# A change to a kernel

A Trainium2 kernel in raw Bass. Each change is traced through the code before it is run; then its result is given, and at the end why.

## The inputs

From the reference program:

~~~python
D_MODEL = 1024
BATCH = 1
SEQ = 512
DEPTH = 1
N_GROUPS = 4
GROUP_WIDTH = D_MODEL // N_GROUPS
HEAD_DIM = 64
GROUP_HEADS = GROUP_WIDTH // HEAD_DIM
CONV_CH = GROUP_WIDTH
CONV_WIDTH = 3
NSA_HEADS = GROUP_HEADS
CMP_LEN = 32
CMP_STRIDE = 16
SLC_LEN = 64
N_SLC = 16
WINDOW = 512
CMP_HIDDEN = GROUP_WIDTH
MLA_HEADS = GROUP_HEADS
Q_LORA = 3 * GROUP_WIDTH // 4
KV_LORA = GROUP_WIDTH // 2
NOPE_DIM = HEAD_DIM
ROPE_DIM = HEAD_DIM // 2
V_DIM = HEAD_DIM
ROPE_THETA = 10000.0
SB_HEADS = GROUP_HEADS
N_BUCKETS = 32
MAX_DISTANCE = 128
D_FF = 4 * D_MODEL
Q_BLOCK = 128
EPS = 1e-6
A_SIZES = [CONV_CH] * 3
NSA_SIZES = [NSA_HEADS * HEAD_DIM] + [HEAD_DIM] * 6 + [3 * NSA_HEADS]
MLA_SIZES = [Q_LORA, KV_LORA, ROPE_DIM]
SB_SIZES = [SB_HEADS * HEAD_DIM] * 3
IN_SIZES = A_SIZES + NSA_SIZES + MLA_SIZES + SB_SIZES
IN_COLS = sum(IN_SIZES)
f32 = jnp.float32
RET_HEADS = 4
RET_DK = 128
RET_DV = 256
RET_CHUNK = 128
GLA_HEADS = 4
GLA_DK = 128
GLA_DV = 256
GLA_RANK = 16
def setup_inputs(seed=0):
    out = dict(first_inputs(seed))
    for name, value in second_inputs(seed + 1).items():
        if name != "x":
            out[name + "_2"] = value
    return out
def setup_inputs(seed=0):
    import zlib
    import numpy as np
    out = dict(_drawn_inputs(seed))
    spreads = {}
    factors = {'conv_b': 3.803,
     'nsa_q_norm': 7.627,
     'nsa_k_norm': 7.966,
     'mla_q_a_norm': 5.567,
     'mla_kv_norm': 3.912,
     'mla_q_norm': 6.123,
     'mla_k_norm': 5.59,
     'norm2_w': 2.71,
     'ret_norm_w_2': 28.0,
     'ret_norm_b_2': 64.0,
     'gla_b_alpha_2': 13.322,
     'gla_norm_w_2': 27.656,
     'attn_sinks_2': 45.512,
     'rel_bias': 3.444,
     'out_norm_w': 3.502,
     'norm_mix_pre_2': 4.314,
     'norm_mix_post_2': 8.0,
     'norm_ffn_pre_2': 7.184,
     'norm_ffn_post_2': 8.0}
    for name, (base, spread) in spreads.items():
        noise = np.random.default_rng([zlib.crc32(name.encode()), seed]).standard_normal(out[name].shape)
        drawn = base * np.exp(spread * noise) if base else spread * noise
        out[name] = __import__('jax').numpy.asarray(drawn.astype(out[name].dtype))
    for name, factor in factors.items():
        out[name] = (out[name] * factor).astype(out[name].dtype)
    return out
~~~

## The kernel

This version passes the check below. Parts that the changes do not touch are left out, as marked.

~~~python
from contextlib import ExitStack
import numpy as np
import concourse.bass as bass
from concourse import mybir
ALU = mybir.AluOpType
ACT = mybir.ActivationFunctionType
F32 = mybir.dt.float32
F32R = mybir.dt.float32r
AX = mybir.AxisListType.X
P = 128
T = 512
NT = T // P
D = 1024
KD = D // P
# ... lines 15 to 17 left out
CMP_LEN, CMP_STRIDE = 32, 16
N_CMP = (T - CMP_LEN) // CMP_STRIDE + 1
NH = 4
HD = 64
N_BUCKETS = 32
# ... lines 23 to 29 left out
RAW = 3
# ... lines 31 to 44 left out
def plan():
# ... lines 46 to 49 left out
    def fm(name, src="h"):
        lin(name, "fm", 1, src)
    def together(names, src="h"):
# ... lines 53 to 55 left out
        ends = order[first:]
        del order[first:]
        return (lambda k0, k1: ("fmk", tuple(names), src, k0, k1)), ends
    def quarters(name, src="h"):
        def quarter(k):
            if k == 0:
                held.extend(together([name], src))
            order.append(held[0](k, k + 2))
            if k + 2 == KD:
                order.extend(held[1])
        held = []
        return [lambda k=k: quarter(k) for k in range(0, KD, 2)]
# ... lines 68 to 71 left out
    def attention(pairs):
        n, steps = len(pairs), []
        for i in range(n + 2):
            for lag, stage in ((0, "att_scores"), (0, "att_norm"), (1, "att_turn"), (2, "att_pv")):
                if 0 <= i - lag < n:
# ... lines 77 to 86 stand in the diff
            put(step)
    def put(step):
        if callable(step):
            step()
        else:
            order.append(step)
    def F(name, src="h"):
        return lambda: fm(name, src)
    def run(steps):
        for step in steps:
            put(step)
    def down(name, nk, key):
        slots[name] = (sum(n for _, n in slots.values()), KD * nk // 8)
        for o in range(KD):
# ... lines 101 to 116 stand in the diff
    filler = []
    for h in range(NH):
# ... lines 119 to 127 stand in the diff
    order.append(("x_again", 0))
    tiles = [(pair, kt) for pair in range(2) for kt in reversed(range(NT))]
    sbs = []
    for n in range(len(tiles) + 2):
        if n < len(tiles):
            sbs.append(("sb_scores",) + tiles[n])
# ... lines 134 to 142 left out
    mixed += sbs[4:5] + sqs(("y", 0), 2) + sbs[5:6] + [("norm", ("y", 0))] + sqs(("y", 1), 2) + sbs[6:7]
    mixed += [("y_out", 0), ("norm", ("y", 1))] + sbs[7:8] + [("y_out", 1)] + sbs[8:cut]
    weave(attention([halves("mla", pair, qt) for pair in range(2) for qt in range(NT)]), mixed)
    run(sbs[cut:cut + 1] + sqs(("y", 2), 2) + sbs[cut + 1:cut + 3] + [("norm", ("y", 2))] + sbs[cut + 3:cut + 4] +
# ... lines 147 to 153 stand in the diff
    part, ends = together([("up1", 0, 0)])
    run([("use_h", "n2"), part(0, KD), ("norm", "n2")] + ends)
    for half in range(2):
        for c in range(half == 0, HALF1):
# ... lines 158 to 168 left out
    part, ends = together([("rq", 0), ("rk", 0), ("rq", 1)])
# ... lines 170 to 180 left out
    run(steps[:1] + sqs(("ret", 3), 2) + steps[1:2] + [("norm", ("ret", 3)), ("ret_out", 3), F("ga"), F(("gq", 0))] +
        steps[2:] + tm(("gv", 0), 4, 512) + [F(("gk", 0)), ("gla_decay", 0), ("gla_scale", 0)])
    for h in range(4):
        nxt = (("gq", h + 1), ("gk", h + 1)) if h < 3 else (("gate", 1, 0), ("wq", 0))
# ... lines 185 to 190 stand in the diff
        run(sqs(("gla", h), 2) + [F(nxt[1]), ("norm", ("gla", h))])
# ... lines 192 to 197 stand in the diff
        filler[4 * at:4 * at] = quarters(("wq", c))
    weave(attention([tuple(("swa", c, hf, qt) for hf in range(2)) for c in range(8) for qt in range(NT)]), filler)
    run(branch(2, [("swa_split", 0)]))
    for c in range(KD):
        run([F(("wout2", c), "m"), ("sq", "post", c)])
# ... lines 203 to 206 left out
    part, ends = together([("fg", 0, 0), ("fu", 0, 0), ("fg", 0, 1)])
# ... lines 208 to 221 left out
RING = {i: n % SPL for n, i in enumerate(SPLIT)}
# ... lines 223 to 225 left out
for n, step in enumerate(ORDER):
    if step[0] in ("tm", "cmp_up") or step[0] == "fm" and step[1] not in TOGETHER:
# ... lines 228 to 238 left out
UNNORMED = ("n1", "n2", "fpre")
FIRST_LOADS = 2
U_WEIGHT = {"n1": "norm1", "n2": "norm2", "fpre": "fpre"}
SEMAPHORES = """x_in0 x_in1 x_in2 x_in3 x_back ones_set r_cols mask_in mixer_in kv_in ksw_in kr_in zeros table_out sq_pe const_in wqb_in misc_in late_in alibi_in alibi_s bias_in y_out
# ... lines 243 to 249 stand in the diff
        self.at = {}
        self.n = {}
        self.sem = {}
    def did(self, name, *key, by=1):
        self.n[name] = self.n.get(name, 0) + by
        assert (name, key) not in self.at, (name, key)
        self.at[(name, key)] = self.n[name]
        return self.sem[name], by
# ... lines 258 to 265 left out
def _program(ctx, nc, a, known):
    C = Counts(known)
    did, after = C.did, C.after
# ... lines 269 to 277 left out
    def sb(name, shape, dt=F32):
        return ctx.enter_context(nc.sbuf_tensor(name, shape, dt))
    bank = [ctx.enter_context(nc.psum_tensor(f"bank{b}", [P, 512], F32)) for b in range(8)]
    x_sb = sb("x_sb", [P, KD, T])
    h_hi, h_lo = sb("h_hi", [P, KD, T], F32R), sb("h_lo", [P, KD, T], F32R)
# ... lines 283 to 288 stand in the diff
    sq_sum = sb("sq_sum", [P, T])
    rstd_t = sb("rstd_t", [P, 3, T])
    tmp = sb("tmp", [P, 2, T])
    attention_only = ExitStack()
# ... lines 293 to 300 stand in the diff
        return area.enter_context(nc.sbuf_tensor(name, shape, dt))
    ones64 = sa("ones64", [P, P])
# ... lines 303 to 311 stand in the diff
    wvb = sa("wvb", [P, NH * HD])
    rope_c, rope_s = sa("rope_c", [QKD, T]), sa("rope_s", [QKD, T])
    sbm = sa("sbm", [P, 3, P])
    part = ExitStack()
    def sp_(name, shape, dt=F32):
# ... lines 317 to 323 stand in the diff
             sp_("u_raw2", [P, 1024])[:]]
    mla_first = ExitStack()
    def sm_(name, shape, dt=F32):
        return mla_first.enter_context(nc.sbuf_tensor(name, shape, dt))
    kv_raw = sm_("kv_raw", [P, 2, T])
    sm_("up to mq", [P, 640 + 1024 - 1024])
    cb_t = sm_("cb_t", [N_CMP, NH, T])
# ... lines 331 to 336 left out
    mq = sp_("mq", [P, NH, T])
    nsa = ExitStack()
    def sn(name, shape, dt=F32):
        return nsa.enter_context(nc.sbuf_tensor(name, shape, dt))
    onehot = sn("onehot", [N_BUCKETS + 1, 640 + 1024])
# ... lines 342 to 347 stand in the diff
    cmp_hv = sn("cmp_hv", [P, 2, NH, 32])
    cmp_vt = sn("cmp_vt_t", [P, NH, HD])
    cmp_p = sn("cmp_p", [P, NT, NH, 32])
    cmp_s = sn("cmp_s_t", [P, 4, NT, NH])
    tab = sn("tab", [NH, 640 + 1024])
# ... lines 353 to 364 left out
    merged = sa("merged_t", [P, KD, T])
    sig = sa("sig", [P, 2, T])
    mixers = ExitStack()
    o_hl = [mixers.enter_context(nc.sbuf_tensor(n, [P, KD, T], F32R)) for n in ("o_hi", "o_lo")]
    inner = ExitStack()
    def si(name, shape, dt=F32):
        return inner.enter_context(nc.sbuf_tensor(name, shape, dt))
# ... lines 372 to 376 left out
    def sg(name, shape, dt=F32):
        return fp.enter_context(nc.sbuf_tensor(name, shape, dt))
# ... lines 379 to 408 left out
    last_t = [sig2[:, 0], sig2[:, 1], sig_g[:, 0], sig_g[:, 1]]
# ... lines 410 to 419 left out
    def full(name):
        b, k = tenants[name]
        return C.sem[f"bank_full{b}"], k + 1
# ... lines 423 to 427 left out
    def ps(name):
        return bank[tenants[name][0]]
# ... lines 430 to 464 left out
    for step in ORDER:
# ... lines 466 to 471 left out
    for step in ORDER:
# ... lines 473 to 481 left out
        last = None
        for step in ORDER[:ORDER.index(("u", key, 0))]:
# ... lines 484 to 496 left out
    def att(u):
        kind = u[0]
        if kind in ("slc", "win"):
            _, h, qt = u
# ... lines 501 to 511 left out
        if kind == "mla":
            _, h, qt = u
# ... lines 514 to 518 left out
        _, c, hf, qt = u
        pb, lo = HD * hf, max(0, qt - 1)
# ... lines 521 to 539 left out
    def _(pe):
        filled = list(range(8))
        def take(name):
            b = filled.pop(0)
            if n_tenants[b]:
                pe.wait_ge(C.sem[f"bank_free{b}"], n_tenants[b])
            tenants[name] = (b, n_tenants[b])
            n_tenants[b] += 1
            return bank[b]
        def fill(name, ins, keep=False):
            b = tenants[name][0]
            ins.then_inc(C.sem[f"bank_full{b}"], 1)
            if not keep:
                filled.append(b)
# ... lines 554 to 559 left out
        def mm(out, lhs, rhs, start, stop, **kw):
            return pe.matmul(out, lhs, rhs, start=start, stop=stop, **kw)
# ... lines 562 to 567 left out
        def slot_free(i, ins=None, name=None):
            if name is not None:
                slot_done[i] = full(name)
            else:
                ins.then_inc(*did("slot_used", i))
# ... lines 573 to 605 left out
        seen_h, chunks_seen = "n1", set()
        for step in ORDER:
            stage = step[0]
            if stage == "bias_tables":
                pe.wait_ge(C.sem["misc_in"], 16 * N_MISC)
# ... lines 611 to 617 stand in the diff
                key = step[1]
                pe.wait_ge(*after("rstd", key))
                out = take(("r_cols", key))
                for t in range(NT):
                    last = mm(out[:, t:t + 1], r_h[0:1, t * P:(t + 1) * P], ones[0:1, 0:1], True, True,
                              skip_group_check=True)
                fill(("r_cols", key), last)
            elif stage in ("apply_h", "use_h"):
                seen_h = step[1]
# ... lines 627 to 635 stand in the diff
                blocks = [(k, names) for k in range(k0, min(k1, KD - 2))]
# ... lines 637 to 648 stand in the diff
                        if not fresh:
                            last = mm(ps(name)[:], w_hi[:, RING[i], wsl], xl[k], False, k == KD - 1)
# ... lines 651 to 657 stand in the diff
                            last = mm(ps(name)[:], w_hi[:, RING[i], wsl], xl[k], False, k == KD - 1)
                            if k == KD - 1:
                                fill(name, last)
                                slot_free(i, name=name)
# ... lines 662 to 699 left out
            elif stage == "down":
# ... lines 701 to 710 left out
                for k in range(nk):
# ... lines 712 to 718 left out
                    last = mm3(out[:], w_hi[:, RING[i], wsl], w_lo[:, RING[i], wsl], hh[:, k], hl[:, k],
                               k == 0 and nm != last_f, k == nk - 1 and (not both or nm == last_f),
                               skip_group_check=both)
# ... lines 722 to 729 left out
            elif stage == "cmp_up":
# ... lines 731 to 738 left out
                for j in range(4 * s, 4 * s + 4):
                    c0 = 32 * j if kv == 0 else 512 + 32 * j - 96
# ... lines 741 to 756 left out
            elif stage == "cmp_down":
# ... lines 758 to 767 left out
                fill("cmp_vt", last)
            elif stage == "toep":
                pe.wait_ge(C.sem["bias_in"], 16 * N_BIAS)
                pe.wait_ge(C.sem["mixer_in"], 16 * N_MIXER)
# ... lines 772 to 784 stand in the diff
                for hf in range(2):
                    take(("cmp_sc", hf))
                for qt in range(NT):
                    for j in range(2):
                        for hf in range(2):
                            pb = HD * hf
                            last = mm(ps(("cmp_sc", hf))[:, (qt * 2 + j) * N_CMP:(qt * 2 + j + 1) * N_CMP],
                                      nq[pb:pb + HD, j, qt * P:(qt + 1) * P], cmp_k[pb:pb + HD, 1, 0:N_CMP],
                                      True, True, skip_group_check=True)
# ... lines 794 to 801 left out
            elif stage == "att_scores":
                for u in step[1]:
                    if u[0] in ("slc", "win"):
                        pe.wait_ge(*after("rstd_used", "nq1"))
                        pe.wait_ge(C.sem["ksw_in"], 16 * 2)
                    elif u[0] == "mla":
                        pe.wait_ge(*after("rstd_used", ("mq", u[1])))
# ... lines 809 to 824 left out
            elif stage == "att_pv":
# ... lines 826 to 836 left out
                pe.wait_ge(*evacuated({"slc": ("v1", NT - 1), "win": ("v1", NT - 1), "mla": ("mv", 1),
# ... lines 838 to 850 left out
            elif stage == "mla_v":
                pe.wait_ge(*after("rstd_used", "ckv"))
                pe.wait_ge(C.sem["wqb_in"], 16 * N_MLA)
                for n in range(2):
                    out = take(("mv", n))
                    for t in range(2):
                        tt = 2 * n + t
                        last = mm(out[:, t * 256:(t + 1) * 256], ckv[:, tt * P:(tt + 1) * P], wvb[:], True, True,
                                  skip_group_check=True)
                    fill(("mv", n), last)
            elif stage == "mla_qk":
# ... lines 862 to 864 left out
                pe.wait_ge(*after("rstd_used", "cq"))
# ... lines 866 to 868 left out
            elif stage == "sb_scores":
# ... lines 870 to 877 left out
                for h in (2 * pair, 2 * pair + 1):
                    fill(("z", h, kt), mm(ps(("z", h, kt))[:, 0:P], ident[:], sbm[:, 2], False, False,
                                          skip_group_check=True), keep=True)
            elif stage == "sb_exp":
                _, pair, kt = step
                w = T - kt * P
                for h in (2 * pair, 2 * pair + 1):
                    out = take_over(("r", h, kt), ("z", h, kt))
                    for j in range(NT - 1, kt, -1):
                        mm(out[:, (j - kt) * P:w], sbm[:, 1], sb_sp[:, h % 2, SB_OFF[j]:SB_OFF[j] + T - j * P],
                           False, False, skip_group_check=True)
                    last = mm(out[:, 0:w], sbm[:, 0], sb_sp[:, h % 2, SB_OFF[kt]:SB_OFF[kt] + w], False, True,
                              skip_group_check=True)
# ... lines 891 to 959 left out
                    fill(("last", c), mm(ps(("last", c))[:], ident[:], last_t[c], False, True))
# ... lines 961 to 976 left out
    def _(act):
# ... lines 978 to 986 left out
        def chain(ins):
            ins.then_inc(C.sem["s_chain"], 1)
            C.n["s_chain"] = C.n.get("s_chain", 0) + 1
            act.wait_ge(C.sem["s_chain"], C.n["s_chain"])
        def copy_out(name, dst, src_ap, scale=1.0):
            act.wait_ge(*full(name))
            act.activation(dst, src_ap, ACT.Copy, scale=scale).then_inc(*release(name))
# ... lines 994 to 1001 left out
        def square(key, c):
            srcs, parts, cols, one, scale, eps, waits = norms[key]
# ... lines 1004 to 1021 left out
        def norm(key):
            srcs, parts, cols, one, scale, eps, waits = norms[key]
# ... lines 1024 to 1048 left out
            t = a["table"].tensor
# ... lines 1050 to 1055 left out
        for at, step in enumerate(ORDER):
# ... lines 1057 to 1067 left out
                act.dma_start(a["table"], tab[:]).then_inc(C.sem["table_out"], 16)
# ... lines 1069 to 1080 left out
                    act.dma_start(onehot[:], a["onehot"]).then_inc(C.sem["misc_in"], 16)
# ... lines 1082 to 1084 left out
            elif stage == "fm":
# ... lines 1086 to 1095 left out
                    t = a["table"].tensor
# ... lines 1097 to 1133 left out
                elif key in ("rg", "gg"):
# ... lines 1135 to 1140 left out
                    act.activation(sig[:, n % 2], ps(name)[:], ACT.Sigmoid).then_inc(*did("gate_s", name))
                elif key == "ga":
                    act.wait_ge(*after("o_ready", 0, KD - 1))
# ... lines 1144 to 1159 left out
                elif key == "wk":
                    if name[1] == 0:
                        act.wait_ge(*after("o_ready", 1, KD - 1))
                    copy_out(name, wk[:, name[1]], ps(name)[:])
                elif key == "fg":
# ... lines 1165 to 1170 left out
                    act.activation(sig_g[:, n % 2], sig2[:, n % 2], ACT.Sigmoid).then_inc(*did("gate_s", name))
            elif stage == "tm":
# ... lines 1173 to 1177 left out
                elif name in (("rv", 1), ("gv", 0), ("gv", 1)):
                    act.wait_ge(*full({"rv1": ("ret_o", 1, 1), "gv0": ("ret_o", 3, 1),
                                       "gv1": ("gla_o", 1, 1)}[name[0] + str(name[1])]))
                for t in range(NT):
# ... lines 1182 to 1188 stand in the diff
                        copy_out((name, t), vt[:, t], ps((name, t))[:])
                if name == "wv":
                    act.wait_ge(*after("o_ready", 1, KD - 1))
# ... lines 1192 to 1198 stand in the diff
                kv = step[2]
                if step[3] < 3:
                    continue
                rows = slice(96 * kv, 96 * kv + 32)
                act.wait_ge(*full(("cmp_u", kv)))
                act.activation(cmp_t[rows], ps(("cmp_u", kv))[rows, 0:256], ACT.Exp,
                               scale=-1.0).then_inc(*did("cmp_s", kv))
            elif stage == "mla_qk":
                h = step[1]
                copy_out(("mq", h), mq[0:QKD, h], ps(("mq", h))[0:QKD, :])
# ... lines 1209 to 1212 left out
            elif stage == "nsa_apply" and step[1] == "ksw":
                act.wait_ge(*after("rstd_used", "ksw"))
                act.dma_start(ks_d[HD:P], ks_d[0:HD]).then_inc(C.sem["ksw_in"], 16)
                act.dma_start(kw_d[0:HD], kw_d[HD:P]).then_inc(C.sem["ksw_in"], 16)
            elif stage == "cmp_scores":
                act.wait_ge(*after("cmp_v", "l"))
                act.activation(cmp_p[:, :, :, 0:N_CMP], cmp_p[:, :, :, 0:N_CMP], ACT.Exp).then_inc(*did("cmp_s", "exp"))
            elif stage == "cmp_turn":
                copy_out("cmp_pt", cmp_pt[:].rearrange("p t q -> p (t q)"), ps("cmp_pt")[:])
            elif stage == "att_scores":
# ... lines 1223 to 1230 left out
                for u in step[1]:
# ... lines 1232 to 1235 left out
                    act.activation(L, L, ACT.Exp, bias=sm[:, 1:2], accum_out=sm[:, 2:3]).then_inc(*did("att_exp", u))
                    if "sink" in A:
                        act.activation(sm[:, 5:6], A["sink"], ACT.Exp, bias=sm[:, 1:2]).then_inc(*did("swa_s", u))
# ... lines 1239 to 1312 left out
                    act.activation(x_sb[:, c], ps(("last", c))[:], ACT.Copy).then_inc(*did("last_x", c))
# ... lines 1314 to 1325 left out
    def _(dve):
        def chain(ins):
            ins.then_inc(C.sem["v_chain"], 1)
            C.n["v_chain"] = C.n.get("v_chain", 0) + 1
            dve.wait_ge(C.sem["v_chain"], C.n["v_chain"])
        def own(name, *key):
            dve.wait_ge(*after(name, *key))
        def split(t, hi, lo, *event):
            chain(dve.tensor_copy(hi, t))
            dve.tensor_tensor(lo, t, hi.bitcast(F32), ALU.subtract).then_inc(*did(*event))
            own(*event)
# ... lines 1337 to 1350 left out
        def scaled(key, dst, src, w, parts=P):
# ... lines 1352 to 1357 left out
        for i, v in enumerate(EPS_VAL):
            ins = dve.memset(small[:, i, 6:7], v)
# ... lines 1360 to 1367 left out
        for step in ORDER:
            stage = step[0]
            if stage == "bias_tables":
                dve.memset(y[:, 5:8], 0.0).then_inc(*did("zeros"))
                for n, (c0, w) in enumerate(TAB):
                    dve.wait_ge(*full(("tab", n)))
                    dve.tensor_copy(tab[:, c0:c0 + w], ps(("tab", n))[0:NH, 0:w]).then_inc(*release(("tab", n)))
# ... lines 1375 to 1385 left out
            elif stage == "r_cols":
                key = step[1]
                dve.wait_ge(*full(("r_cols", key)))
                dve.tensor_copy(r_col[:, 0:NT], ps(("r_cols", key))[:, 0:NT]).then_inc(*release(("r_cols", key)))
            elif stage in ("apply_h", "y_out"):
# ... lines 1391 to 1395 left out
                def normed(c):
# ... lines 1397 to 1400 left out
                    scaled(nk, tmp[:, c % 2], src, w).then_inc(*did(*event))
# ... lines 1402 to 1414 left out
            elif stage == "fm":
# ... lines 1416 to 1443 left out
                elif key in ("ac", "au", "ab"):
                    c = name[1]
                    dve.wait_ge(*full(name))
# ... lines 1447 to 1453 stand in the diff
                    else:
                        own("conv_y", c)
                        ins = dve.tensor_tensor(y[:, c], ps(name)[:], conv_t[:, 1, 2:2 + T], ALU.mult)
                    ins.then_inc(*release(name))
                    dve.wait_ge(*evacuated(name))
                elif key == "wout":
# ... lines 1460 to 1463 left out
                    dve.tensor_tensor(x_sb[:, c], ps(name)[:], x_sb[:, c], ALU.add).then_inc(*release(name))
                elif key == "wout2":
# ... lines 1466 to 1469 left out
                    dve.tensor_copy(merged[:, c], ps(name)[:]).then_inc(*release(name))
# ... lines 1471 to 1486 left out
                elif key == "br":
# ... lines 1488 to 1492 left out
                    ins = dve.tensor_tensor(t, ps(name)[:], sig[:, n % 2], ALU.mult)
                    ins.then_inc(*release(name))
# ... lines 1495 to 1507 left out
                elif key == "fu":
# ... lines 1509 to 1520 left out
                    split(t, hid2[0][:, c], hid2[1][:, c], "hid", "down2", half, c)
            elif stage == "tm" and step[4] < step[5] - 1:
                continue
# ... lines 1524 to 1531 stand in the diff
            elif stage == "down":
                _, name, nk, o = step
                nm = (name[0], name[1], o)
# ... lines 1535 to 1539 left out
                if name[0] == "down1" or name[1] == 1:
# ... lines 1541 to 1543 left out
                    dve.tensor_tensor(dst, ps(nm)[:], dst, ALU.add).then_inc(*release(nm))
                else:
                    dve.tensor_copy(f_acc[:, o], ps(nm)[:]).then_inc(*release(nm))
            elif stage == "cmp_x":
# ... lines 1548 to 1555 left out
                for half in range(2):
                    ins = dve.tensor_tensor(t[:, 8 * half:8 * half + 8, 0:N_CMP],
                                            v4[:, :, 0, half:half + N_CMP],
                                            pos[:, 8 * half:8 * half + 8, None].to_broadcast([P, 8, N_CMP]), ALU.add)
                ins.then_inc(*did("cmpx", kv))
                own("cmpx", kv)
            elif stage == "nsa_apply" and step[1] == "ksw":
                own("rstd", "ksw")
                rs = rstd("ksw")
                for dst, p0 in ((kw_d, HD), (ks_d, 0)):
                    ins = dve.scalar_tensor_tensor(out=dst[p0:p0 + HD], in0=ks_d[p0:p0 + HD], scalar=col("nsa_k", 1)[p0:p0 + HD],
# ... lines 1567 to 1569 left out
                ins.then_inc(*did("rstd_used", "ksw"))
                own("rstd_used", "ksw")
            elif stage == "nsa_apply":
# ... lines 1573 to 1575 left out
                scaled(name, dst, dst, col("nsa_q")).then_inc(*did("rstd_used", name))
# ... lines 1577 to 1601 left out
                own("cmp_v", "hv")
            elif stage == "cmp_apply":
                own("rstd", "kcmp")
                scaled("kcmp", cmp_k[:, 1, 0:N_CMP], cmp_k[:, 0, 0:N_CMP], col("nsa_k", 0))\
# ... lines 1606 to 1611 stand in the diff
                dve.wait_ge(*evacuated("cmp_bias"))
            elif stage == "cmp_scores":
                chain(dve.memset(cmp_p[:], 0.0))
                p3 = cmp_p[:].rearrange("p a b c -> p (a b) c")[:, :, 0:N_CMP]
                bc = lambda i: cmp_s[:, i].rearrange("p a b -> p (a b)")[:, :, None].to_broadcast([P, NT * NH, N_CMP])
                dve.wait_ge(*evacuated("cmp_bias"))
                for hf in range(2):
                    n = ("cmp_sc", hf)
                    dve.wait_ge(*full(n))
                    dve.tensor_tensor(cmp_p[:, :, hf:NH:2, 0:N_CMP], ps(n)[:, 0:NT * 2 * N_CMP]
                                      .rearrange("p (a b c) -> p a b c", a=NT, b=2), cmp_bias[:, :, hf:NH:2],
                                      ALU.add).then_inc(*release(n))
                dve.wait_ge(*evacuated(n))
                chain(dve.tensor_reduce(cmp_s[:, 0].rearrange("p a b -> p (a b)"), p3, AX, ALU.max))
                chain(dve.tensor_scalar(cmp_s[:, 0], cmp_s[:, 0], NEG / 10, None, ALU.max))
                dve.tensor_tensor(p3, p3, bc(0), ALU.subtract).then_inc(*did("cmp_v", "l"))
                own("cmp_s", "exp")
                chain(dve.tensor_reduce(cmp_s[:, 1].rearrange("p a b -> p (a b)"), p3, AX, ALU.add))
# ... lines 1630 to 1636 stand in the diff
                for u in step[1]:
                    A = att(u)
                    n = att_at[u]
                    L, sm = att_l[:, n % 4, 0:A["w"]], small[:, n % 4]
# ... lines 1641 to 1673 left out
            elif stage == "swa_split":
                dve.wait_ge(*full(("br", 1, KD - 1)))
# ... lines 1676 to 1678 left out
            elif stage == "mla_lora":
                own("rstd", "cq")
                for c in range(2):
                    ins = scaled("cq", cq[:, c], cq[:, c], col("mla_qa", c))
                ins.then_inc(*did("rstd_used", "cq"))
                own("rstd_used", "cq")
                own("rstd", "ckv")
                scaled("ckv", ckv[:], ckv[:], col("mla_kv")).then_inc(*did("rstd_used", "ckv"))
                own("rstd_used", "ckv")
            elif stage == "mla_rope_k":
# ... lines 1689 to 1692 left out
                dve.tensor_tensor(kr[:, 0], kr[:, 0], kr[:, 1], ALU.add).then_inc(*did("mla_k"))
                own("mla_k")
            elif stage == "mla_qk":
                h = step[1]
                dve.wait_ge(*full(("mk", h)))
                dve.tensor_tensor(mk[0:QKD, h], ps(("mk", h))[0:QKD, :], kr[:, 0], ALU.add).then_inc(*release(("mk", h)))
                dve.wait_ge(*evacuated(("mk", h)))
            elif stage == "mla_rope_q":
# ... lines 1701 to 1704 left out
                dve.tensor_tensor(mq[0:QKD, h], mq[0:QKD, h], kr[:, 1], ALU.add).then_inc(*did("mla_q", h))
                own("mla_q", h)
            elif stage == "mla_scale":
                h = step[1]
                own("rstd", ("mk", h))
                scaled(("mk", h), mk[0:QKD, h], mk[0:QKD, h], col("mla_k", parts=QKD)).then_inc(*did("rstd_used", ("mk", h)))
                own("rstd", ("mq", h))
                scaled(("mq", h), mq[0:QKD, h], mq[0:QKD, h], col("mla_q", parts=QKD)).then_inc(*did("rstd_used", ("mq", h)))
# ... lines 1713 to 1736 left out
            elif stage == "ret_sum":
# ... lines 1738 to 1740 left out
                dve.tensor_tensor(tmp[:, 1], mix_o[:, 0], mix_o[:, 1], ALU.add).then_inc(*did("ret_s", h))
            elif stage == "ret_mean":
                h = step[1]
                dve.wait_ge(*full(("mean", h)))
                dve.tensor_scalar(tmp[:, 0], ps(("mean", h))[:], -1 / 256, None, ALU.mult).then_inc(*release(("mean", h)))
                dve.wait_ge(*evacuated(("mean", h)))
                for e in range(2):
                    if h >= 1:
                        own("ret_done", h - 1, e)
                    dve.tensor_tensor(ret_d[:, e], mix_o[:, e], tmp[:, 0], ALU.add).then_inc(*did("ret_d", h, e))
                own("ret_d", h, 1)
            elif stage in ("ret_out", "gla_out"):
                h = step[1]
# ... lines 1754 to 1763 stand in the diff
                    ins.then_inc(*did("ret_done" if ret else "gla_done", h, e))
                    own("ret_done" if ret else "gla_done", h, e)
                    if ret:
                        ins = dve.scalar_tensor_tensor(out=t, in0=t, scalar=col("ret_b", c), in1=silu[:, e],
                                                       op0=ALU.add, op1=ALU.mult)
                    else:
                        ins = dve.tensor_tensor(t, t, silu[:, e], ALU.mult)
# ... lines 1771 to 1779 stand in the diff
                dve.wait_ge(C.sem["late_in"], 16 * 4)
                g0, g1 = g_ln, g_b
                dve.tensor_scalar(g_eb, ps(("gz", h))[:], col("b_alpha", h), 0.0, ALU.add, ALU.min)\
# ... lines 1783 to 1788 left out
                dve.tensor_tensor(g_ed[:].rearrange("p (n c) -> p n c", c=GC),
                                  b4[:, :, GC - 1:GC].to_broadcast([P, NGC, GC]), b4, ALU.subtract)\
                   .then_inc(*did("gla_v", "d", h))
            elif stage == "gla_scale":
# ... lines 1793 to 1802 left out
                dve.tensor_tensor(kf[:, h % 2], kf[:, h % 2], g_ed[:], ALU.mult).then_inc(*did("gla_v", "kd", h))
# ... lines 1804 to 1809 left out
            elif stage == "gla_states":
                h = step[1]
                for n in range(NGC - 1):
                    dve.wait_ge(*full(("kv", h, n)))
                    src = ps(("kv", h, n))[:, 0:256]
                    if n == 0:
                        ins = dve.tensor_copy(g_st[:, 0], src)
                    else:
                        dve.wait_ge(*evacuated(("kv", h, n - 1)))
                        a_n = g_eb[:, (n + 1) * GC - 1:(n + 1) * GC]
                        ins = dve.scalar_tensor_tensor(out=g_st[:, n], in0=g_st[:, n - 1], scalar=a_n, in1=src,
                                                       op0=ALU.mult, op1=ALU.add)
                    ins.then_inc(*release(("kv", h, n)))
            elif stage == "last_add":
                r = rstd("fpost")
                for c in range(KD):
# ... lines 1826 to 1829 left out
                    for part in halves_t if c == 0 else [slice(0, T)]:
                        if c == 0:
                            own("rstd", "fpost", halves_t.index(part))
                        ins = dve.scalar_tensor_tensor(out=t[:, part], in0=f[:, part], scalar=col("fpost", c),
                                                       in1=r[:, part], op0=ALU.mult, op1=ALU.mult)
                    if c < N_PE:
                        ins.then_inc(*did("last_t", c))
                    else:
                        chain(ins)
                        dve.tensor_tensor(x_sb[:, c], x_sb[:, c], t, ALU.add).then_inc(*did("x_ready", "fpost", c))
            elif stage == "residual":
# ... lines 1841 to 1845 left out
                ins = scaled(key, t, merged[:, c], col(key, c))
                if c == KD - 1:
                    ins.then_inc(*did("rstd_used", key))
# ... lines 1849 to 1851 left out
                dve.tensor_tensor(x_sb[:, c], x_sb[:, c], t, ALU.add).then_inc(*did("x_ready", key, c))
# ... lines 1853 to 1855 left out
    def _(pool):
# ... lines 1857 to 1869 left out
        for n, i in enumerate(SPLIT):
# ... lines 1871 to 1875 left out
            hi, lo, raw = w_hi[:, RING[i]], w_lo[:, RING[i]], w_raw[:, n % RAW]
# ... lines 1877 to 1888 left out
        for step in ORDER:
# ... lines 1890 to 1917 left out
        sp.wait_ge(C.sem["y_out"], 16 * KD)
# ... lines 1919 to 1969 left out
    ab, ac, au, nq, kc, vc, ks, vs, kw, vw, ng, cq, ckv, kr, sq, sk, sv = [
        w1[:, at[i]:at[i + 1]] for i in range(len(sizes))]
# ... lines 1972 to 1993 left out
    rq, rk, rv, rg, gq, gk, gv, gg, ga, sq, sk, sv, gate = [w2[:, at[i]:at[i + 1]] for i in range(len(sizes))]
# ... lines 1995 to 2005 left out
    sq = sq.reshape(D, 16, HD)[:, pairs].reshape(D, 1024)
# ... lines 2007 to 2069 left out
    a["table"] = nc.dram_tensor("table", (NH, 640 + 1024), F32, kind="Internal").ap()
# ... lines 2071 to 2083 left out
~~~

## The check

Each version is built for the chip and then run in the instruction-level simulator with its race detector on. The run must end, and the outputs must be finite and agree with the reference within bounds. A version can fail by a data race, a semaphore race, a deadlock, NaN or inf, wrong values, a read of memory that it has not written, or a refusal by the build. The simulator fills memory that was never written with NaN and refuses most reads of bytes that still belong to an earlier tile. The race detector takes semaphore waits and drains, with what follows from them, as order. Queue order serves between TensorE's matmuls and transposes, except in the row-tile case below; on another engine it does not order a compute instruction's write after an earlier compute instruction's read, whatever the distance. It also counts as data races, when nothing orders them, two engines on one PSUM bank and 32-partition quadrant, reads included; two matmuls from different row tiles of one tiling mode into one bank and quadrant; and two Pool instructions in which different Q7 cores both read or both write the same 16 partitions, the cores being counted from each operand's start partition. A wait on an engine's compute instruction covers its earlier compute instructions. Most reads of SBUF or PSUM bytes last written under another tensor's name are refused, padding included.

## Change 1, to the kernel above

~~~diff
--- before.py
+++ after.py
@@ -77,10 +77,13 @@
                     steps.append((stage, pairs[i - lag]))
         return steps
     def weave(main, filler):
-        n = 0
+        n, turned = 0, False
         for i, step in enumerate(main):
             put(step)
+            turned |= step[0] == "att_turn"
             while n < len(filler) and n * len(main) < (i + 1) * len(filler):
+                if turned and not callable(filler[n]) and filler[n][0] == "sb_scores" and step[0] in ("att_scores", "att_norm"):
+                    break
                 put(filler[n])
                 n += 1
         for step in filler[n:]:
@@ -101,16 +104,18 @@
             order.append(("down", name, nk, o))
             if name[1] == 1:
                 order.append(("sq", key, o))
-    for c in range(KD):
-        run([("u", "n1", c), ("sq", "n1", c)])
+    for c in range(KD + 3):
+        run([("u", "n1", c)] * (c < KD) + [("sq", "n1", c - 3)] * (c >= 3))
     part, ends = together(("kvc", "ksw"))
-    run([part(0, KD - 1), ("norm", "n1"), part(KD - 1, KD)] + ends)
+    run([("fmk", ("kvc",), "h", 0, 4, "hi"), ("fmk", ("ksw",), "h", 0, 4, "hi"),
+         ("fmk", ("kvc", "ksw"), "h", 0, 4, "lo"), part(4, KD)])
     def U(kv, s):
         return lambda: lin(("cmp", kv, s), "cmp_up", 1, kv, s)
     v1 = tm("v1", 4, 396)
-    run([("sq", "ksw", 0), ("cmp_x", 0), F("nq0"), ("cmp_x", 1), ("bias_tables", 0), ("norm", "ksw"),
-         ("nsa_apply", "ksw"), F("nq1"), ("sq", "nq0", 0), U(0, 0), F("cq0"), ("sq", "nq1", 0), ("norm", "nq0"),
-         ("nsa_apply", "nq0"), U(0, 1), F("cqr"), ("norm", "nq1"), ("nsa_apply", "nq1"), ("sq", "cq", 0),
+    nq0 = quarters("nq0")
+    run(nq0[:1] + [("norm", "n1")] + ends + nq0[1:] + [("sq", "ksw", 0), ("cmp_x", 0), ("cmp_x", 1), ("bias_tables", 0), ("norm", "ksw"),
+         ("nsa_apply", "ksw"), F("nq1"), ("sq", "nq0", 0), U(0, 0), F("cq0"), ("sq", "nq1", 0), U(0, 1),
+         ("norm", "nq0"), ("nsa_apply", "nq0"), F("cqr"), ("norm", "nq1"), ("nsa_apply", "nq1"), ("sq", "cq", 0),
          ("sq", "cq", 1), U(0, 2), F("ckv"), ("norm", "cq"), ("sq", "ckv", 0), U(0, 3), F("sq0"), ("norm", "ckv"),
          ("mla_lora", 0), U(1, 0), F("sq1"), ("mla_rope_k", 0), U(1, 1), F("sk0"), ("r_cols", "n1"), U(1, 2),
          F("sk1"), U(1, 3), v1[0], v1[1], v1[2], ("cmp_turn_h", 0), ("toep", 0), v1[3]])
@@ -119,9 +124,11 @@
         lin4 = quarters((("ac", 0), ("au", 0), ("ab", 0), ("ac", 1))[h])
         filler += [("mla_qk", h), ("sq", ("mk", h), 0)] + lin4[:2] + [("mla_rope_q", h), ("sq", ("mq", h), 0),
                    ("norm", ("mk", h))] + lin4[2:] + [("norm", ("mq", h)), ("mla_scale", h)]
-    run([("cmp_bias", 0), ("cmp_down", 0), ("sq", "kcmp", 0), ("mla_v", 0)] + filler[:5] + [("norm", "kcmp"), ("cmp_apply", 0)] +
-        filler[5:10] + [("cmp_scores", 0)] + filler[10:16] + [("cmp_turn", 0)])
-    filler = filler[16:]
+    run([("cmp_down", 0), ("sq", "kcmp", 0), ("mla_v", 0)] + filler[:3] + [("norm", "kcmp"), ("cmp_apply", 0),
+        ("cmp_bias", 0)] + filler[3:4] + [("cmp_bias", 1)] + filler[4:8] + [("cmp_bias", 2)] + filler[8:9] +
+        [("cmp_bias", 3)] + filler[9:10] + filler[11:13] + [("cmp_scores", 0)] + filler[13:15] + filler[10:11] +
+        [("cmp_turn", 0)])
+    filler = filler[15:]
     def halves(kind, pair, qt):
         return tuple((kind, 2 * pair + hf, qt) for hf in range(2))
     weave(attention([halves(kind, pair, qt) for pair in range(2) for qt in range(NT) for kind in ("slc", "win")]), filler)
@@ -147,7 +154,7 @@
         [("y_out", 2)] + sbs[cut + 4:-2])
     part, ends = together([("wout", c) for c in range(3)])
     run([part(0, 2), sbs[-2], part(2, 3), sbs[-1], ("x_again", 1)] + sqs(("y", 3), 2) +
-        [part(3, 6), ("norm", ("y", 3)), ("y_out", 3), part(6, KD)])
+        [part(3, 4), ("norm", ("y", 3)), part(4, 6), ("y_out", 3), part(6, KD)])
     for c in range(KD):
         run(ends[c:c + 1] or [F(("wout", c))])
         run([("u", "n2", c), ("sq", "n2", c)])
@@ -185,6 +192,8 @@
         run([F(("gg", h, 0)), F(("gg", h, 1)), ("gla_turn", h), ("gla_states", h)])
         if h < 3:
             put(("gla_decay", h + 1))
+        if h:
+            put(("gla_split", h - 1))
         run([F(nxt[0]), ("gla_chunks", h)])
         if h == 1:
             run(tm(("gv", 1), 4, 512))
@@ -192,6 +201,7 @@
         if h < 3:
             put(("gla_scale", h + 1))
         put(("gla_out", h))
+    put(("gla_split", 3))
     run([F(("wk", c)) for c in range(2)] + tm("wv", 2, 256))
     filler = branch(1, whole=quarters)[4:]
     for c, at in ((1, 0), (2, 3), (3, 5), (4, 8), (5, 10), (6, 13), (7, 15)):
@@ -243,7 +253,7 @@
 w_hi wa_hi w_lo slot_used v_chain s_chain sq_s sq_v rstd rstd_used ms_lo
 h_t h_hi u_hi h_ready x_pool p_chain bias_v bcast_v gate_v nsa_v cmpx cmp_s cmp_v att_l att_n att_exp att_p att_tr att_done
 lora mla_k mla_q mla_rot sb_sp sb_exp sb_a sb_pe conv_y y_ready p_conv hid_s hid x_ready ret_s ret_a ret_d ret_done sil
-o_ready m_ready gla_v gla_s gla_kd gla_st gla_a gla_done prod gate_s merged merged_hl q_s swa_s ft lo_t table last_t last_x""".split()
+o_ready m_ready gla_v gla_s gla_kd gla_st gla_a gla_done gla_t prod gate_s merged merged_hl q_s swa_s ft lo_t table last_t last_x""".split()
 class Counts:
     def __init__(self, known):
         self.known = known
@@ -283,6 +293,8 @@
     w_raw = sb("w_raw", [P, RAW, 1024])
     w_hi, w_lo = sb("w_hi_t", [P, SPL, 1024], F32R), sb("w_lo_t", [P, SPL, 1024], F32R)
     par = sb("par", [P, -(-NPCOL // 32) * 32])
+    small = sb("small", [P, 4, 8])
+    r_col = small[:, :, 7]
     ones = sb("ones", [P, P])
     ident = sb("ident", [P, P])
     sq = sb("sq", [P, 2, T])
@@ -293,8 +305,6 @@
     att_l, att_pt = [attention_only.enter_context(nc.sbuf_tensor(n, [P, k, T], F32)) for n, k in (("att_l_t", 4), ("att_pt", 2))]
     attention_only.close()
     u2_lo05 = sb("u2_lo05", [P, 6, T], F32R)
-    small = sb("small", [P, 4, 8])
-    r_col = small[:, :, 7]
     r_h = sb("r_h", [P, T])
     area = ExitStack()
     def sa(name, shape, dt=F32):
@@ -303,9 +313,9 @@
     flip = sa("flip", [P, P])
     causal = sa("causal", [P, T])
     y = sa("y", [P, KD, T])
-    v1 = sa("v1", [P, NT, 396])
-    gates = sa("gates", [P, NT, 12])
-    rb = sa("rb", [N_BUCKETS + 1, NH])
+    v1 = sa("v1", [P, NT, 400])
+    gates = sa("gates_t", [P, NT, 16])[:, :, 0:12]
+    rb = sa("rb_t", [N_BUCKETS + 1, HD])[:, 0:NH]
     w2k, w2v = sa("w2k", [P, 2, P]), sa("w2v", [P, 2, HD])
     wqb = sa("wqb", [P, 2, NH, QKD])
     wkb = sa("wkb", [P, NH, QKD])
@@ -317,7 +327,7 @@
         return part.enter_context(nc.sbuf_tensor(name, shape, dt))
     nq, ks_d, kw_d, s_qk = x_sb[:, 0:2], x_sb[:, 2], x_sb[:, 3], x_sb[:, 4:8]
     cq, kr = y[:, 4:6], y[0:QKD, 6:8]
-    conv_t = sa("conv_t", [P, 2, 2 + T])
+    conv_t = sa("conv_t_t", [P, 2, 32 + T])[:, :, 0:2 + T]
     cmp_pt = sa("cmp_pt_t", [P, NT, P])
     cmp_x = sp_("cmp_xt", [P, 2 * 16 * 32])
     u_raw = [y[:, 0:2].rearrange("p c t -> p (c t)"), y[:, 2:4].rearrange("p c t -> p (c t)"),
@@ -342,6 +352,7 @@
     nsa.close()
     toep = sn("toep", [P, NH, T])
     cmp_bias = sn("cmp_bias_t", [P, NT, NH, N_CMP])
+    sn("up to cmp_t", [P, 16])
     cmp_t = sn("cmp_t", [P, 256])
     cmp_h = sn("cmp_h", [P, 4, 32])
     cmp_k = sn("cmp_k_t", [P, 2, 32])
@@ -611,7 +622,7 @@
                 pe.wait_ge(*after("bcast_v"))
                 for n, (c0, w) in enumerate(TAB):
                     out = take(("tab", n))
-                    fill(("tab", n), mm(out[0:NH, 0:w], rb[:], onehot[:, c0:c0 + w], True, True))
+                    fill(("tab", n), mm(out[0:NH, 0:w], rb, onehot[:, c0:c0 + w], True, True))
             elif stage == "norm":
                 ms(step[1], len(norms[step[1]][0]))
             elif stage == "r_cols":
@@ -627,9 +638,9 @@
             elif stage == "y_out":
                 seen_h = "y"
             elif stage == "fmk":
-                _, names, src, k0, k1 = step
+                _, names, src, k0, k1, *only = step
                 for name in names:
-                    if k0 == 0:
+                    if k0 == 0 and only != ["lo"]:
                         slot_ready(SLOTS[name][0])
                         take(name)
                 xh, xl = u_of.get(seen_h, lin_src[src]) if src == "h" else lin_src[src]
@@ -637,12 +648,12 @@
                 blocks += [(k, (name,)) for name in names for k in range(max(k0, KD - 2), k1)]
                 for k, some in blocks:
                     fresh = src == "h" and ("h_ready", seen_h, k) not in chunks_seen
-                    if fresh:
+                    if fresh and only != ["lo"]:
                         pe.wait_ge(*after("u_hi" if seen_h in UNNORMED else "h_hi", seen_h, k))
                     else:
                         x_chunk_ready(src, some[0], k)
                     wsl = slice(k * P, (k + 1) * P)
-                    for name in some:
+                    for name in some if only != ["lo"] else ():
                         i = SLOTS[name][0]
                         mm(ps(name)[:], w_hi[:, RING[i], wsl], xh[k], k == 0, False)
                         last = mm(ps(name)[:], w_lo[:, RING[i], wsl], xh[k], False, False)
@@ -651,7 +662,7 @@
                             if k == KD - 1:
                                 fill(name, last)
                                 slot_free(i, name=name)
-                    if fresh:
+                    if fresh and only != ["hi"]:
                         x_chunk_ready(src, some[0], k)
                         for name in some:
                             i = SLOTS[name][0]
@@ -772,13 +783,15 @@
                 for h in range(NH):
                     fill(("toep", h), mm(take(("toep", h))[:], flip[:], toep[:, h], True, True))
             elif stage == "cmp_bias":
-                out = take("cmp_bias")
-                for qt in range(NT):
-                    for h in range(NH):
-                        last = mm(out[:, (qt * NH + h) * N_CMP:(qt * NH + h + 1) * N_CMP],
-                                  cb_t[:, h, qt * P:(qt + 1) * P], flip[0:N_CMP, P - N_CMP:P], True, True,
-                                  skip_group_check=True)
-                fill("cmp_bias", last)
+                qt = step[1]
+                if qt == 0:
+                    take("cmp_bias")
+                for h in range(NH):
+                    last = mm(ps("cmp_bias")[:, (qt * NH + h) * N_CMP:(qt * NH + h + 1) * N_CMP],
+                              cb_t[:, h, qt * P:(qt + 1) * P], flip[0:N_CMP, P - N_CMP:P], True, True,
+                              skip_group_check=True)
+                if qt == NT - 1:
+                    fill("cmp_bias", last)
             elif stage == "cmp_scores":
                 pe.wait_ge(*after("rstd_used", "kcmp"))
                 pe.wait_ge(*after("rstd_used", "nq1"))
@@ -1182,7 +1195,7 @@
                     if name == "v1":
                         if t == 0:
                             act.wait_ge(*evacuated(("r_cols", "n1")))
-                        copy_out((name, t), v1[:, t], ps((name, t))[:, 0:396], scale=r_col[:, t:t + 1])
+                        copy_out((name, t), v1[:, t, 0:396], ps((name, t))[:, 0:396], scale=r_col[:, t:t + 1])
                     elif name == "wv":
                         copy_out((name, t), wv[:, t], ps((name, t))[:, 0:256])
                     else:
@@ -1192,7 +1205,7 @@
                     act.dma_start(alibi[:, 15], a["alibi"]).then_inc(C.sem["alibi_in"], 16)
                 if name == "v1":
                     act.wait_ge(*evacuated(("v1", NT - 1)))
-                    act.activation(gates[:], v1[:, :, 384:396], ACT.Exp, scale=-1.0).then_inc(*did("cmp_s", "g"))
+                    act.activation(gates, v1[:, :, 384:396], ACT.Exp, scale=-1.0).then_inc(*did("cmp_s", "g"))
             elif stage == "cmp_down":
                 copy_out("cmp_k", cmp_k[:, 0, 0:N_CMP], ps("cmp_k")[:, 0:N_CMP])
             elif stage == "cmp_up":
@@ -1447,7 +1460,7 @@
                     v = conv_t[:, 0, 2:2 + T]
                     if key == "ac":
                         if c == 0:
-                            chain(dve.memset(conv_t[:], 0.0))
+                            chain(dve.memset(conv_t, 0.0))
                         ins = dve.tensor_tensor(conv_t[:, 1, 2:2 + T], ps(name)[:], r_h[:], ALU.mult)
                     elif key == "au":
                         ins = dve.tensor_tensor(v, ps(name)[:], conv_t[:, 1, 2:2 + T], ALU.mult)
@@ -1524,8 +1537,8 @@
             elif stage == "tm" and step[2] == "v1":
                 last_h = ("v1", NT - 1)
                 own("cmp_s", "g")
-                chain(dve.tensor_scalar(gates[:], gates[:], 1.0, None, ALU.add))
-                dve.reciprocal(gates[:], gates[:]).then_inc(*did("gate_v"))
+                chain(dve.tensor_scalar(gates, gates, 1.0, None, ALU.add))
+                dve.reciprocal(gates, gates).then_inc(*did("gate_v"))
                 own("gate_v")
             elif stage == "tm":
                 last_h = (step[2], NT - 1)
@@ -1606,6 +1619,8 @@
                     .then_inc(*did("rstd_used", "kcmp"))
                 own("rstd_used", "kcmp")
             elif stage == "cmp_bias":
+                if step[1] < NT - 1:
+                    continue
                 dve.wait_ge(*full("cmp_bias"))
                 dve.tensor_copy(cmp_bias[:].rearrange("p a b c -> p (a b c)"),
                                 ps("cmp_bias")[:, 0:NT * NH * N_CMP]).then_inc(*release("cmp_bias"))
@@ -1630,7 +1645,7 @@
                 chain(dve.tensor_scalar(cmp_s[:, 1], cmp_s[:, 1], 1e-30, None, ALU.max))
                 chain(dve.reciprocal(cmp_s[:, 2], cmp_s[:, 1]))
                 chain(dve.tensor_tensor(cmp_s[:, 3], cmp_s[:, 2],
-                                        gates[:].rearrange("p t (h c) -> p t h c", c=3)[:, :, :, 0], ALU.mult))
+                                        gates.rearrange("p t (h c) -> p t h c", c=3)[:, :, :, 0], ALU.mult))
                 dve.tensor_tensor(p3, p3, bc(3), ALU.mult).then_inc(*did("cmp_v", "p"))
                 own("cmp_v", "p")
             elif stage == "att_scores":
@@ -1754,10 +1769,10 @@
                 ret = stage == "ret_out"
                 key = ("ret" if ret else "gla", h)
                 own("rstd", key)
-                if not ret and h == 0:
-                    dve.wait_ge(*full(("br", 0, KD - 1)))
                 for e in range(2):
                     c = 2 * h + e
+                    if not ret and h:
+                        own("o_ready", 1, c - 2)
                     src = ret_d[:, e] if ret else mix_o[:, e]
                     t = tmp[:, e]
                     ins = scaled(key, t, src, col("ret_w" if ret else "gla_w", c))
@@ -1771,9 +1786,21 @@
                     if e == 1:
                         ins.then_inc(*did("rstd_used", key))
                         own("rstd_used", key)
+                    elif ret:
+                        chain(ins)
                     else:
-                        chain(ins)
-                    split(t, o_hl[0][:, c], o_hl[1][:, c], "o_ready", 0 if ret else 1, c)
+                        ins.then_inc(*did("gla_t", h))
+                    if ret:
+                        split(t, o_hl[0][:, c], o_hl[1][:, c], "o_ready", 0, c)
+            elif stage == "gla_split":
+                h = step[1]
+                if h == 0:
+                    dve.wait_ge(*full(("br", 0, KD - 1)))
+                own("gla_t", h)
+                own("rstd_used", ("gla", h))
+                for e in range(2):
+                    c = 2 * h + e
+                    split(tmp[:, e], o_hl[0][:, c], o_hl[1][:, c], "o_ready", 1, c)
             elif stage == "gla_decay":
                 h = step[1]
                 own("gla_s", "ln", h)
~~~

### Trace

1. The diff, in order.
   - `weave` gains `turned` and a `break`.
   - `("sq","n1")` lags `("u","n1")` by three. The first `fmk` splits into "hi" and "lo". `nq0` becomes quarters, `norm n1` moves, and `norm nq0` moves behind `U(0, 1)`.
   - `cmp_bias` moves behind `mla_qk 0` in four stages, and the filler cut becomes 15.
   - `norm ("y",3)` moves earlier.
   - `gla_split` and semaphore `gla_t` are new.
   - `small` moves. `v1`, `gates`, `rb` and `conv_t` are padded and sliced, and "up to cmp_t" adds a pad.
   - The PE `fmk` and `cmp_bias` branches, ACT `v1`/`gates`, and the DVE conv, gates, `cmp_bias`, `gla_out` and `gla_split` code follow.

2. `weave`: can a filler step be lost? The `break` leaves `n` unchanged. A later `att_turn` or `att_pv` step fails the condition and goes on, and `for step in filler[n:]` puts the rest. Nothing is dropped.

3. The n1 loop has c = 0..10. At c=0 it emits u 0, at c=3 u 3 and sq 0, and at c=10 sq 7 only. Eight of each result, in order.

4. `fmk` "hi" for kvc: k=0 takes the bank, waits `u_hi` 0, and issues the w_hi product with start and the w_lo product. k=1..3 follow. ksw does the same on its own bank. In "lo", `only != ["lo"]` stops a second `take`. The wait branch goes to `x_chunk_ready`. `fresh` was computed before it, so it stays True, and the low product is issued with start False. `part(4, KD)` carries both banks to k=7, where `fill` happens once. Each product occurs once per k. Whether "hi" marks chunks as seen rests on the helper: "hi" calls it in neither branch while `fresh` holds, so "lo" still finds them fresh. Products are complete.

5. `nq0` quarters: the first call with k=0 registers the slot and issues k=0,1 before `norm n1`. Banks kvc, ksw, nq0 and the norm's are at most four of eight. Its end step comes after `norm n1` and after the kvc/ksw ends, so evacuation into `x_sb[:, 0:2]` follows the squares of x. No cycle appears in the printed lines.

6. Filler indices, eleven per head: 0 mla_qk, 1 sq mk, 2-3 quarters, 4 rope_q, 5 sq mq, 6 norm mk, 7-8 quarters, 9 norm mq, 10 scale; then 11 mla_qk 1, 12 sq mk 1, 13-14 quarters. The new run uses 0-2, 3, 4-7, 8, 9, 11-12, 13-14, 10. All fifteen appear once. Scale 0 works on `mq`/`mk` head 0, while mla_qk 1 writes head 1. Coverage is exact.

7. `cmp_bias` on PE and DVE: bank taken at qt=0, columns (qt*4+h)*31 up to 496, `fill` at qt=3. DVE skips steps 0..2 and waits `full`. Each product has start True and stop True, so first_mm clearing the bank's bits harms nothing: the Trainium skill's PSUM page says bits are cleared, not data. `cmp_scores` still waits `evacuated("cmp_bias")`. The PSUM side is sound.

8. What of the operand `cb_t`? The new order is cmp_down, sq kcmp, mla_v, mla_qk 0, sq mk 0, a quarter, norm kcmp, cmp_apply, cmp_bias 0, then cmp_bias 1..3 further on. Before, cmp_bias stood ahead of mla_qk 0.
   - `cb_t` is allocated by `sm_` in `mla_first`, after `kv_raw` (4096 bytes) and `sm_("up to mq", ...)` (2560 bytes). It spans bytes 6656 to 14848 of that area.
   - `mq = sp_("mq", [P, NH, T])` follows in `part`, below which `mla_first` nests. The pad is called "up to mq", and the new `sn("up to cmp_t", ...)` shows the naming: a pad ends where the named tensor starts. So `cb_t`, of the same free size as `mq`, appears to lie on `mq`. The close of `mla_first` and any tensor before `mq` are in lines 331 to 336, left out.

9. Who writes `mq` first? ACT in `mla_qk`: `copy_out(("mq", h), mq[0:QKD, h], ...)`, with the sole wait `full(("mq", 0))`. That bank is filled at mla_qk 0, ahead of all four cmp_bias stages. Nothing makes ACT wait for `cmp_bias` to be filled. `mq[0:96, 0, :]` covers partitions 0..30, which `cb_t[:, 0, ...]` uses. The old order protected the bytes: PE reads of `cb_t` came before the matmul whose `full` ACT awaits. The new order removes that.

10. Race or refused read? After mla_qk 0, PE takes a weight quarter and the kcmp norm before cmp_bias 0. ACT's copy needs only the filled bank, so it lands first. If the mk squares are made on ACT behind the copy, PE's wait on them also orders the copy before the read; lines 1004 to 1021, which decide this, are left out. Then cmp_bias 0, h=0, reads bytes last written under `mq`, which the simulator refuses. If unordered, it would be a race.

11. `gla_split`: for h=0, `gla_out` writes `tmp[:, 0]` with `gla_t` and `tmp[:, 1]` with `rstd_used`; the split waits on both. In h=1 the split comes before `gla_out 1`, which waits `o_ready 1, c-2` (c=2 gives 0, c=3 gives 1). For h=3 the split follows the loop. Is e=0 finished before being read? `own("gla_t", h)` closes it. The wait on `("br", 0, 7)` moves with the first `o_hl` write. The reuse of `silu` is guarded by `own("rstd_used", key)` after the product of e == 1, which stands in the diff.

12. Padding: `v1[:, t, 0:396]` is written, and 384:396 read for gates. `conv_t` is memset on the slice that is read. `gates` and `rb` are used as access patterns with the same shapes. `r_cols` reads into `r_col` are unchanged. Growth is small: 64 + 64 + 240 + 240 + 64 bytes. `norm ("y",3)` and `y_out 3` keep their order.

13. Weighing: the strongest fault is `cb_t` read after `mq` head 0 is stored on the same bytes, met at the first cmp_bias and on nearly any schedule. It hangs on an allocation partly left out, but the pad's name and sizes point to overlap. A refused read of another tensor's bytes is forecast, with a race as the second form.

Verdict before the run: it reads memory that it has not written, or goes out of bounds (chance of passing: 40 in 100).

### Result

The version failed with a data race.

~~~text
RaceCondition: Single-core race (core 0)
WRITE(mq) without proper synchronization with prior op READ(cb_t) which is PE instruction #434, but this WRITE is only synchronized with PE instructions through #426.
Prior Instruction I-590 :  PE Matmult wait:S[bank_free0]>=6 out=[dt.float32@bank0_set:[[512, 128], [1, 31]]] in=[dt.float32@flip_set+97:[[128, 31], [1, 31]], dt.float32@cb_t_set:[[2048, 31], [1, 128]]] start_tensor_calc=True stop_tensor_calc=True tile_size=(32, 128) tile_position=(0, 0) 
Current Instruction I-9726 : ACT Activation wait:S[bank_full1]>=5 out=[dt.float32@mq_set:[[2048, 96], [1, 512]]] in=[dt.float32@bank1_set:[[512, 96], [1, 512]], 0, 1, 0] func=ActivationFunctionType.Copy  update:S[bank_free1]++1
~~~

## Trying a fix

Steps 8 and 9 found this. I-590 is `cmp_bias` 0 at h=0, PE #434; I-9726 is ACT's `mq` head 0 copy, whose `bank_full1` wait covers PE only through #426. All `cb_t` reads must precede `mla_qk` 0; an ACT wait would likely deadlock against the norm of `("mk", 0)`.

~~~diff
--- before.py
+++ after.py
@@ -125,7 +125,7 @@
         filler += [("mla_qk", h), ("sq", ("mk", h), 0)] + lin4[:2] + [("mla_rope_q", h), ("sq", ("mq", h), 0),
                    ("norm", ("mk", h))] + lin4[2:] + [("norm", ("mq", h)), ("mla_scale", h)]
-    run([("cmp_down", 0), ("sq", "kcmp", 0), ("mla_v", 0)] + filler[:3] + [("norm", "kcmp"), ("cmp_apply", 0),
-        ("cmp_bias", 0)] + filler[3:4] + [("cmp_bias", 1)] + filler[4:8] + [("cmp_bias", 2)] + filler[8:9] +
-        [("cmp_bias", 3)] + filler[9:10] + filler[11:13] + [("cmp_scores", 0)] + filler[13:15] + filler[10:11] +
+    run([("cmp_down", 0), ("cmp_bias", 0), ("cmp_bias", 1), ("sq", "kcmp", 0), ("cmp_bias", 2), ("cmp_bias", 3),
+         ("mla_v", 0)] + filler[:3] + [("norm", "kcmp"), ("cmp_apply", 0)] + filler[3:10] +
+        filler[11:13] + [("cmp_scores", 0)] + filler[13:15] + filler[10:11] +
         [("cmp_turn", 0)])
     filler = filler[15:]
~~~

PE now reads `cb_t` in all four stages before the `mla_qk` 0 matmuls, so the bank count that ACT awaits covers those reads. The stages also precede `mla_v`, as before the change, and all fifteen filler steps still appear once. One bank stays held across the kcmp squares, which eight banks should carry. The main risk is a second fault in the untested later parts, above all in the delayed `gla_split`. Chance of passing: 71 in 100.

The patched version passed the check.

The pass confirms that the moved stages put real order between the reads and the copy, which cures the fault; it was not run on a chip. The patch gives up the spread of `cmp_bias` over the filler. "All `cb_t` reads must precede `mla_qk` 0" is too strict: only the reads that share bytes with head 0 must come before this copy, and a semaphore wait that closes no cycle could order them too. The deadlock was a guess at left-out lines; the pass shows no `gla_split` fault.

## Why change 1 failed

The check's own rule decides: order between engines comes from semaphore waits, drains and what follows from them. Before the change `("cmp_bias", 0)` stood ahead of `mla_qk` 0, so the wait on the filled bank covered every read. A chip could be harmed too: the Trainium skill's overview page calls unsynchronised concurrent access a real hazard, and ACT could overwrite bias data before PE reads it.

The trace in hindsight. Step 10 went wrong: "ACT's copy needs only the filled bank, so it lands first". A permission to start early was taken as a completion order. Nothing printed makes PE wait for that copy before `cmp_bias` 0. The run lists the read as the prior operation, contrary to the step.

Step 10 also leaned on the squares of mk. The printed PE `norm` branch issues `ms(...)`, and `norm ("mk", 0)` is filler index 6, behind `cmp_bias` 0 and 1; the norm ahead of them is that of `kcmp`. So no printed wait ties PE to the mq copy. Step 13 carried the error on by ranking the refused read above the race. Steps 8 and 9, which decide the case, hold.

The patched version keeps the four stages by `qt`. Each of them reads head 0, so with that split, and with the filled bank as ACT's only wait for those reads, all four stand ahead of `mla_qk` 0.

To carry over. When a stage that reads an overlaid buffer moves behind the producer of its successor, compare the last read with the exact PE instruction that the overwriting engine waits for. If no wait or drain, nor what follows from them, orders the two either way, forecast a race, not a refused read.
